# A change to a kernel

A Trainium2 kernel in raw Bass. Each change is traced through the code before it is run; then its result is given, and at the end why.

## The inputs

From the reference program:

~~~python
D_MODEL = 2048
BATCH = 1
SEQ = 256
DEPTH = 2
D_MIX = D_MODEL
RET_HEADS = 4
RET_DIM = D_MIX // 4
RET_HEAD_DIM = RET_DIM // RET_HEADS
RET_CHUNK = 128
ROPE_BASE = 10000.0
HG_HEADS = 4
HG_DIM = D_MIX // 4
HG_HEAD_DIM = HG_DIM // HG_HEADS
HG_CHUNK = 64
M_DIM = D_MIX - RET_DIM - HG_DIM
M_HEAD_DIM = 64
M_HEADS = M_DIM // M_HEAD_DIM
M_GROUPS = 2
M_STATE = 128
M_CONV = 4
M_CHUNK = 128
M_CONV_DIM = M_DIM + 2 * M_GROUPS * M_STATE
D_FF = 4 * D_MODEL
DEEPNORM_ALPHA = (2 * DEPTH) ** 0.25
DEEPNORM_BETA = (8 * DEPTH) ** -0.25
LN_EPS = 1e-5
RMS_EPS = 1e-6
N_ADA = 6
IN_SPLITS = (RET_DIM, RET_DIM, RET_DIM, RET_DIM,
             HG_DIM, HG_DIM, HG_DIM, HG_DIM,
             M_DIM, M_CONV_DIM, M_HEADS)
IN_COLS = 4 * RET_DIM + 4 * HG_DIM + M_DIM + M_CONV_DIM + M_HEADS
kernel_name = "hymba_style_ret_hgrn2_ssd_deepnorm_adaln"
_drawn_inputs = setup_inputs
def setup_inputs(seed: int = 0) -> dict:
    key = jax.random.key(seed)
    ks = jax.random.split(key, 20)
    f32 = jnp.float32
    nrm = lambda k, shp, s: jax.random.normal(k, shp, f32) * s
    dt0 = jnp.exp(jax.random.uniform(ks[12], (DEPTH, M_HEADS), f32, math.log(1e-3), math.log(1e-1)))
    return {
        "x": nrm(ks[0], (BATCH, SEQ, D_MODEL), 1.0),
        "c": nrm(ks[1], (BATCH, D_MODEL), 1.0),
        "positions": jnp.tile(jnp.arange(SEQ, dtype=jnp.int32)[None], (BATCH, 1)),
        "lb_logits": nrm(ks[2], (DEPTH, HG_DIM), 0.1),
        "w_in": nrm(ks[3], (DEPTH, D_MODEL, IN_COLS), D_MODEL ** -0.5),
        "w_out": nrm(ks[4], (DEPTH, D_MIX, D_MODEL), D_MIX ** -0.5 * DEEPNORM_BETA),
        "w_ada": nrm(ks[5], (DEPTH, D_MODEL, N_ADA * D_MODEL), 0.3 * D_MODEL ** -0.5),
        "b_ada": nrm(ks[6], (DEPTH, N_ADA * D_MODEL), 0.02),
        "ln_g": 1.0 + nrm(ks[7], (DEPTH, 2, D_MODEL), 0.02),
        "ln_b": nrm(ks[8], (DEPTH, 2, D_MODEL), 0.02),
        "hg_norm_w": 1.0 + nrm(ks[9], (DEPTH, HG_DIM), 0.02),
        "m_conv_w": nrm(ks[10], (DEPTH, M_CONV, M_CONV_DIM), M_CONV ** -0.5),
        "m_conv_b": nrm(ks[11], (DEPTH, M_CONV_DIM), 0.02),
        "m_dt_bias": dt0 + jnp.log(-jnp.expm1(-dt0)),
        "m_a_log": jnp.log(jax.random.uniform(ks[13], (DEPTH, M_HEADS), f32, 1.0, 16.0)),
        "m_d": 1.0 + nrm(ks[14], (DEPTH, M_HEADS), 0.02),
        "m_norm_w": 1.0 + nrm(ks[15], (DEPTH, M_DIM), 0.02),
        "w1": nrm(ks[16], (DEPTH, D_MODEL, D_FF), D_MODEL ** -0.5),
        "w2": nrm(ks[17], (DEPTH, D_FF, D_MODEL), D_FF ** -0.5 * DEEPNORM_BETA),
    }
def setup_inputs(seed=0):
    import zlib
    import numpy as np
    out = dict(_drawn_inputs(seed))
    spreads = {}
    factors = {'lb_logits': 5.962, 'hg_norm_w': 8.0, 'm_conv_b': 5.687, 'm_d': 8.0, 'm_norm_w': 7.327}
    for name, (base, spread) in spreads.items():
        noise = np.random.default_rng([zlib.crc32(name.encode()), seed]).standard_normal(out[name].shape)
        drawn = base * np.exp(spread * noise) if base else spread * noise
        out[name] = __import__('jax').numpy.asarray(drawn.astype(out[name].dtype))
    for name, factor in factors.items():
        out[name] = (out[name] * factor).astype(out[name].dtype)
    return out
~~~

## The kernel

This version passes the check below. Parts that the changes do not touch are left out, as marked.

~~~python
import math
from contextlib import ExitStack
import numpy as np
import concourse.bass as bass
from concourse import mybir
ALU = mybir.AluOpType
ACT = mybir.ActivationFunctionType
AX = mybir.AxisListType
F32 = mybir.dt.float32
F32R = mybir.dt.float32r
BF16 = mybir.dt.bfloat16
I32 = mybir.dt.int32
ds = bass.ds
P = 128
D = 2048
SEQ = 256
DEPTH = 2
KT = D // P
DFF = 4 * D
IN_COLS = 6672
UW = 1024
RAW_SLOTS, W_SLOTS = 10, 6
PRO_SLOTS = 16
AHEAD = 4
ADA_LAG = 6
NPASS = 25
NUNIT = NPASS * KT
FF0 = 9
TAIL, LAST_TAIL = 4, 6
H_AT = {0: 0, 1: 1, 2: 2, 4: 3, 6: 4, 8: 5, 10: 6, 12: 7}
RES_AT = {4: (0, 0), 5: (0, 1), 7: (1, 0), 8: (1, 1), 10: (2, 0), 11: (2, 1), 14: (3, 0), 15: (3, 1)}
BY_POOL = [[], []]
GROUPS = 4
ALPHA = (2 * DEPTH) ** 0.25
LN_EPS, RMS_EPS = 1e-5, 1e-6
ADA_SEQ = [0, 1, 2, 3, 6, 7, 8, 9, 4, 5, 10, 11, 12, 13, 14, 15, 18, 19, 20, 21, 16, 17, 22, 23]
ADA_POS = {q: s for s, q in enumerate(ADA_SEQ)}
ADA_PLAN = [[(6, 0, 18), (7, 19, 34), (8, 35, 50), (9, 75, 92), (4, 93, 106), (5, 107, 134),
# ... lines 39 to 41 left out
ADA_AT = [{}, {}]
ADA_DUE = [{due: q for q, _, due in plan} for plan in ADA_PLAN]
# ... lines 44 to 48 left out
OUT_ORDER = [4, 5, 6, 7, 0, 1, 2, 3] + list(range(8, 16))
TWO_PI = 2 * math.pi
# ... lines 51 to 53 left out
MAGIC = 1.5 * 2.0 ** 23
K_ID, K_TRI, K_DG = 0, 128, 128 + 384
K_KEEP = K_DG + 1024
K_ML = K_KEEP
K_LM, K_FREQ = K_ML + 9 * 128, K_ML + 9 * 128 + 1024
K_ALL = K_FREQ + 64
T_C, T_HGW, T_CB, T_MNW, T_CW, T_LB, T_LNG, T_LNB = 192, 208, 216, 240, 256, 352, 360, 408
def constants():
# ... lines 62 to 82 left out
    k[:, K_FREQ:K_FREQ + 64] = np.float32(1.0) / (np.float32(10000.0) ** expo)
    return k
def hybrid_trunk(nc, x, c, positions, lb_logits, w_in, w_out, w_ada, b_ada, ln_g, ln_b, hg_norm_w,
                 m_conv_w, m_conv_b, m_dt_bias, m_a_log, m_d, m_norm_w, w1, w2, consts, out):
    with ExitStack() as ctx:
        place = {"at": (nc.sbuf_base + 63) // 64 * 64}
        def sb(name, shape, dt=F32, at=None):
            size = int(np.prod(shape[1:])) * (2 if dt == BF16 else 4)
            if at is None:
                at = place["at"]
                place["at"] += (size + 31) // 32 * 32
            t = nc.alloc_sbuf_tensor_at(name, shape, dt, offset=at)
            return t
        base = place["at"]
        X = sb("X", [P, 2, D])
        DIAG = sb("DIAG", [P, P], at=place["at"])
# ... lines 99 to 105 left out
        RAW = sb("RAW", [P, RAW_SLOTS, UW])
        WL = sb("WL", [P, RAW_SLOTS, UW], F32R, at=raw_at)
        WH = sb("WH", [P, W_SLOTS, UW], F32R)
        ADR = sb("ADR", [P, 2, UW])
        ACC = sb("ACC", [P, UW])
        K = sb("K", [P, K_KEEP])
        MLR = sb("MLR", [P, 9 * P], F32R)
        LM = sb("LM", [P, 8 * P], BF16)
        COS = sb("COS", [P, 2, 64])
        SIN = sb("SIN", [P, 2, 64])
        PT = sb("PT", [P, 456])
        ADA = sb("ADA", [P, DEPTH * 96])
        CT = sb("CT", [P, KT])
        LBT = sb("LBT", [P, DEPTH * 4])
        OML = sb("OML", [P, DEPTH * 4])
        MD = sb("MD", [P, DEPTH * 16])
        DTB = sb("DTB", [16, DEPTH])
        NA = sb("NA", [16, DEPTH])
        SC = sb("SC", [P, 2, KT])
        SH = sb("SH", [P, 2, KT])
        IDR = sb("IDR", [16, 16], F32R)
# ... lines 127 to 135 left out
        BN = sb("BN", [P, 2, 4, 6])
        MV = sb("MV", [P, 2, 2])
        NMR = sb("NMR", [P, 2])
        EPS = sb("EPS", [P, 1])
        RV = sb("RV", [P, 8])
        RR = sb("RR", [P, 8])
        RA = sb("RA", [P, 8])
        SSQ = sb("SSQ", [P, 8])
        DTC = sb("DTC", [P, 2, 2, 16])
        CROSSK = sb("CROSSK", [P, P])
        IDLE = sb("IDLE", [P, 4])
        ACT_IDLE = sb("ACT_IDLE", [P, 1])
        SM = sb("SM", [P, P])
        SX = sb("SX", [P, P])
        w_at = place["at"]
        KB = 1024
        def W(name, kb, shape, dt=F32):
            return sb(name, shape, dt, at=w_at + kb * KB)
        XS = W("XS", 0, [P, 2, 1024])
        QT = W("QT", 8, [P, 4, SEQ])
        KTt = W("KTt", 12, [P, 4, SEQ])
        LF = W("LF", 16, [P, 2, 512])
        LFh = W("LFh", 16, [P, 2, 512], F32R)
        LFl = W("LFl", 4, [P, 2, 512], F32R)
        V = W("V", 20, [P, 2, 512])
        SG = W("SG", 24, [P, 2, 512])
        MS = W("MS", 28, [P, 8, P])
# ... lines 163 to 166 left out
        E, EQ = E2[:, 0], EQ2[:, 0]
        U = sb("U", [P, 8, SEQ], at=t2h_at + 8 * KB)
        CV = sb("CV", [P, 8, SEQ], at=t2l_at + 8 * KB)
        XD = sb("XD", [P, 2, 1024], at=t2h_at + 8 * KB)
        BU = W("BU", 4, [P, 4, SEQ])
        DTR = W("DTR", 1, [16, SEQ])
        BC = W("BC", 8, [P, 4, SEQ])
        CB2 = W("CB2", 12, [P, 4, SEQ])
        SB = W("SB", 12, [P, 2, 384])
        DTW = [sb(f"DTW{i}", [16, SEQ], at=w_at + (28 + i) * KB) for i in range(4)]
        CUM = sb("CUM", [16, SEQ], at=t2l_at + 14 * KB)
        CUMh = sb("CUMh", [16, SEQ], F32R, at=t2h_at)
        CUMl = sb("CUMl", [16, SEQ], F32R, at=t2h_at + 1 * KB)
        DTT = sb("DTT", [16, SEQ], at=t2l_at + 15 * KB)
        MW = sb("MW", [P, 2, 2, 384], at=t2l_at + 8 * KB)
        QK = W("QK", 20, [P, 2, 1024])
# ... lines 183 to 185 left out
        RSG = W("RSG", 12, [P, 2, 512])
        RQT = sb("RQT", [P, 4, SEQ], at=t2h_at + 8 * KB)
        RKT = sb("RKT", [P, 4, SEQ], at=t2h_at + 12 * KB)
        SR = sb("SR", [P, 4, 384], at=t2l_at + 8 * KB)
        RO = W("RO", 28, [P, 2, 512])
        ZS = W("ZS", 20, [P, 2, 1024])
        JUNK = W("JUNK", 24, [P, 8, P])
        TX = W("TX", 0, [P, 4, SEQ])
        TM = {1: W("TM1", 20, [P, 4, SEQ]), 2: W("TM2", 8, [P, 4, SEQ])}
        TM[3] = TM[2]
        HJ = W("HJ", 0, [P, P])
        LNG = W("LNG", 8, [P, D])
        GB = W("GB", 16, [P, D])
        LNB = W("LNB", 24, [P, D])
        Y4 = W("Y4", 0, [P, 4, 512])
        R, SQ = Y4[:, 0:2, :], Y4[:, 2:4, :]
        PACC = [[ACC, W("ACC2", 24, [P, UW])], [W("ACC3", 28, [P, UW]), W("ACC4", 4, [P, UW])]]
        RAW2 = sb("RAW2", [P, PRO_SLOTS - RAW_SLOTS, UW], at=t2h_at)
        ST = W("ST", 0, [P, 4, P])
        CS = W("CS", 3, [KT, P])
        LMs = W("LMs", 8, [P, 1024])
        FREQ = W("FREQ", 12, [P, 64])
        POSI = sb("POSI", [P, 2], I32, at=w_at + 13 * KB)
        POSF = W("POSF", 14, [P, 2])
        ANG = W("ANG", 16, [P, 2, 64])
        RND = W("RND", 17, [P, 2, 64])
        S2 = W("S2", 18, [P, 2, 64])
        E16 = W("E16", 19, [P, KT])
        LX = W("LX", 20, [P, 8])
        LMX = W("LMX", 21, [P, 4])
        AL = W("AL", 22, [16, DEPTH])
        PB = [ctx.enter_context(nc.psum_tensor(f"PB{i}", [P, 512], F32)) for i in range(8)]
        class Signal:
            def __init__(self, name, per=0, first=0):
                self.sem = ctx.enter_context(nc.semaphore(name))
                self.per, self.first = per, first
            def at(self, layer, count):
                return self.first + layer * self.per + count
        raw_in = [Signal(f"raw_in{i}", 0, 16 * 64 // PRO_SLOTS) for i in range(RAW_SLOTS)]
        raw2_in = [Signal(f"raw2_in{i}") for i in range(PRO_SLOTS - RAW_SLOTS)]
        hi_done = Signal("hi_done", NUNIT)
        lo_done = Signal("lo_done", NUNIT - len(BY_POOL[0]))
        lo_pool = Signal("lo_pool", len(BY_POOL[0]))
        unit_done = Signal("unit_done", NUNIT, W_SLOTS)
        set_free = Signal("set_free", 7)
        ada_in = [Signal(f"ada_in{i}", 16 * 96) for i in range(2)]
        ada_mac = Signal("ada_mac", 192, 64 + 2)
        ada_sum = Signal("ada_sum", 12, 4)
        ada_cols = Signal("ada_cols", 12, 4)
        tail = Signal("tail", 6)
        x_ready = Signal("x_ready", 12, 6)
        x_res = Signal("x_res", 2)
        x_out = Signal("x_out")
        xT = Signal("xT", 16)
        hT_hi = Signal("hT_hi", 32)
        hT_tx = Signal("hT_tx", 32)
        hT_ready = Signal("hT_ready", 32)
        cols_set = Signal("cols_set", 2)
        t2_T = Signal("t2_T", 3)
        t2_hi = Signal("t2_hi", 16)
        t2_ready = Signal("t2_ready", 16)
        rs_in = Signal("rs_in", 5)
        rs_act = Signal("rs_act", 5)
        ln_u = Signal("ln_u")
        ln_diag = Signal("ln_diag")
        ln_w = Signal("ln_w")
        rs_out = Signal("rs_out", 3)
        hg_f = Signal("hg_f", 4)
        hg_k = Signal("hg_k", 1)
        hg_lnf = Signal("hg_lnf", 1)
        hg_logT = Signal("hg_logT", 1)
        hg_log = Signal("hg_log", 1)
        hg_lo = Signal("hg_lo", 1)
        hg_x = Signal("hg_x", 8)
        hg_e = Signal("hg_e", 8)
        hg_eq = Signal("hg_eq", 8)
# ... lines 262 to 329 left out
            def __init__(self, eng, sig):
                self.eng, self.sig, self.n = eng, sig, 0
            def __call__(self, ins):
                ins.then_inc(self.sig.sem, 1)
                self.n += 1
                self.eng.wait_ge(self.sig.sem, self.n)
# ... lines 336 to 344 left out
        ident = K[:, K_ID:K_ID + P]
        ones = K[:, K_TRI + P:K_TRI + P + 1]
        ones_all = K[:, K_TRI + P:K_TRI + 2 * P]
        HG_X, HG_X1, HG_S, HG_M = [2, 5, 8, 11], [3, 6, 9, 12], [6, 9, 12, 15], [7, 10, 13, 15]
        HG_O = [(2, 8), (2, 11), (2, 14), (3, 4), (3, 8), (3, 11), (3, 14), (4, 4)]
        CONV = [(3, 4), (3, 5), (3, 7), (3, 8), (3, 10), (3, 11), (3, 13), (3, 14)]
        HG_EARLY = (1, 5)
        M_CUM, M_ARG = [3, 4, 5, 6, 7, 8, 10, 11], [4, 5, 6, 7, 8, 9, 11, 12]
        M_MUL, M_Y = [5, 6, 7, 8, 9, 10, 12, 13], [6, 7, 8, 9, 11, 12, 13, 14]
        def ada_bank(n):
            return 1 if n < 2 * KT else 3
        def width(p):
            return 528 if p == 3 else UW
        def bank(p, b):
            return PB[4 * (p % 2) + b]
        def work(p, b):
            return PB[4 * (1 - p % 2) + b]
        def is_gate(q):
            return q % 12 // 2 in (2, 5)
        def cols_at(layer, q):
            return ADA_POS[12 * layer + q] + 1
        def ada_arrived(a):
            return ada_in[a % 2].sem, 16 * ((a - 64) // 2 + 1)
        def ada_added(a):
            return a + 1 + 2
        def pro_slot(a):
            i = a % PRO_SLOTS
            return (RAW[:, i, :], raw_in[i].sem) if i < RAW_SLOTS else (RAW2[:, i - RAW_SLOTS, :],
                                                                        raw2_in[i - RAW_SLOTS].sem)
        def by_pool(layer, n):
            return n in BY_POOL[layer]
        def lo_ready(layer, n):
            before = sum(u <= n for u in BY_POOL[layer])
            if by_pool(layer, n):
                return lo_pool.sem, lo_pool.at(layer, before)
            return lo_done.sem, lo_done.at(layer, n + 1 - before)
        def raw_slot(layer, n):
            return (layer * NUNIT + n) % RAW_SLOTS
        def raw_landed(layer, n):
            return raw_in[0].first + 16 * ((layer * NUNIT + n) // RAW_SLOTS + 1)
        def wh_slot(layer, n):
            return (layer * NUNIT + n) % W_SLOTS
        def unit_width(n):
            return width(n // KT) if n < FF0 * KT else UW
        def bc(ap, shape):
            return ap.broadcast_to(shape)
        block = ctx.enter_context(nc.Block())
        @block.sync
        def _(sp):
            def ada_load(a):
                q, k = divmod(a, 16)
                if a >= 64 + 2:
                    sp.wait_ge(ada_mac.sem, ada_added(a - 2))
                row, col = ADA_SEQ[q] // 12 * D + k * P, ADA_SEQ[q] % 12 * UW
                sp.dma_start(ADR[:, a % 2, :], w_ada_r[row:row + P, col:col + UW]).then_inc(ada_in[a % 2].sem, 16)
            def raw_load(layer, n, src):
                slot = raw_slot(layer, n)
                if layer == 0 and n < RAW_SLOTS:
                    sp.wait_ge(ada_mac.sem, 2 + 64 - PRO_SLOTS + n + 1)
                else:
                    sp.wait_ge(unit_done.sem, unit_done.at(layer, n + 1) - RAW_SLOTS)
                w = src.shape[1]
                sp.dma_start(RAW[:, slot, 0:w], src).then_inc(raw_in[slot].sem, 16)
# ... lines 408 to 413 left out
            for layer in range(DEPTH):
                for p in range(FF0):
                    for kt in range(KT):
                        n = p * KT + kt
# ... lines 418 to 424 left out
                for g in range(GROUPS):
                    for m in range(4 * KT):
                        s, kt = divmod(m, KT)
                        n = FF0 * KT + g * 64 + m
                        if s < 2:
                            src = w1_r[ds(layer * D + kt * P, P), ds(g * D + s * UW, UW)]
# ... lines 431 to 442 left out
        def _(pool):
# ... lines 444 to 450 left out
            pool.wait_ge(pro_x.sem, 16)
            pool.memset(NMR[:, :], 0.0).then_inc(x_ready.sem, 6)
            pool.wait_ge(ada_mac.sem, 64 + 2)
            for dst, src in ((LMs[:, :], consts[:, K_LM:K_LM + 1024]), (MLR[:, :], consts[:, K_ML:K_LM]),
                             (K[:, K_DG:], consts[:, K_DG:K_KEEP])):
                pool.dma_start(dst, src).then_inc(pro_k.sem, 16)
            def add_y(layer, k, half):
                for b in range(4):
                    r, col = b // 2, half * UW + (b % 2) * 512
                    pool.wait_ge(gated.sem, gated.at(layer, k + b + 1))
                    xc = X[:, r, col:col + 512]
                    pool.tensor_tensor(xc, xc, Y4[:, b, :], ALU.add).then_inc(x_add.sem, 1)
            def load_ln(layer, s):
                pool.dma_start(LNG[:, :], ln_g_r[ds(layer * 2 + s, 1), :].squeeze(0).partition_broadcast(P)
                               ).then_inc(ln_gb_in.sem, 16)
                pool.dma_start(LNB[:, :], ln_b_r[ds(layer * 2 + s, 1), :].squeeze(0).partition_broadcast(P)
                               ).then_inc(ln_gb_in.sem, 16)
            def load_gate_bias(layer, s, half):
                pool.dma_start(GB[:, half * UW:(half + 1) * UW],
                               b_ada[ds(layer, 1), (2 + 3 * s) * D + half * UW:(2 + 3 * s) * D + (half + 1) * UW
                                     ].squeeze(0).partition_broadcast(P)).then_inc(gb_in[half].sem, 16)
            for layer in range(DEPTH):
                for p in range(FF0):
                    for kt in range(KT):
                        at, n = (p, kt), p * KT + kt
# ... lines 476 to 520 left out
        def _(act):
# ... lines 522 to 550 left out
            act.activation(AL[:, :], AL[:, :], ACT.Exp).then_inc(pro_act.sem, 1)
            act.wait_ge(pro_dve.sem, 1)
            act.activation(LX[:, :], LX[:, :], ACT.Exp).then_inc(pro_act.sem, 1)
            act.wait_ge(pro_dve.sem, 2)
            act.activation(SIN[:, :, :], ANG[:, :, :], ACT.Sin).then_inc(pro_act.sem, 1)
            act.activation(S2[:, :, :], ANG[:, :, :], ACT.Sin, scale=0.5).then_inc(pro_act.sem, 1)
            def hi_split(layer, n):
                w, k = unit_width(n), raw_slot(layer, n)
                act.wait_ge(raw_in[k].sem, raw_landed(layer, n))
                act.wait_ge(unit_done.sem, unit_done.at(layer, n + 1) - W_SLOTS)
                act.activation(WH[:, wh_slot(layer, n), 0:w], RAW[:, k, 0:w], ACT.Copy).then_inc(hi_done.sem, 1)
            def t_out(tt_, src, k, dst, hi_sig, scale, bias):
                for j in range(2):
                    s = scale[:, j:j + 1] if scale is not None else 1.0
                    b = bias[:, j:j + 1] if bias is not None else 0.0
                    cols = src[:, j * SEQ:(j + 1) * SEQ]
                    act.activation(tt_[:, (k + j) % 4, :], cols, ACT.Identity, bias=b, scale=s)
                    act.activation(dst[:, j, :], cols, ACT.Identity, bias=b, scale=s).then_inc(hi_sig.sem, 1)
            def h_tiles(layer, s, b):
                if b == 0:
                    act.wait_ge(cols_set.sem, cols_set.at(layer, s + 1))
                act.wait_ge(xT.sem, xT.at(layer, 8 * s + b + 1))
                for j in range(2):
                    kt = 2 * b + j
                    cols = work(s * FF0, b % 4)[:, j * SEQ:(j + 1) * SEQ]
                    bias, scale = SH[:, s, kt:kt + 1], SC[:, s, kt:kt + 1]
                    act.activation(HTh[:, kt, :], cols, ACT.Identity, bias=bias, scale=scale).then_inc(hT_hi.sem, 1)
                    if kt >= 4:
                        act.wait_ge(hT_ready.sem, hT_ready.at(layer, 16 * s + kt - 3))
                    act.activation(TX[:, kt % 4, :], cols, ACT.Identity, bias=bias, scale=scale
                                   ).then_inc(hT_tx.sem, 1)
            def t2_chunk(layer, which, p, banks, kt0, count0, weights=None):
                act.wait_ge(t2_T.sem, t2_T.at(layer, which))
                for i, b in enumerate(banks):
                    kt, k = kt0 + 2 * i, count0 + 2 * i
                    if k >= 6:
                        act.wait_ge(t2_ready.sem, t2_ready.at(layer, k - 2))
                    t_out(TM[which], work(p, b), k, T2h[:, kt:kt + 2, :], t2_hi,
                          None if weights is None else weights[:, 2 * i:2 * i + 2], None)
            def rsqrt(layer, k, cols):
                act.wait_ge(rs_in.sem, rs_in.at(layer, k))
                act.activation(RA[:, 0:cols], RV[:, 0:cols], ACT.Sqrt).then_inc(rs_act.sem, 1)
            def ln_sqrt(count, r0, r1):
                act.wait_ge(rs_in.sem, count)
                act.activation(RA[:, r0:r1], MV[:, r0:r1, 1], ACT.Sqrt, bias=EPS[:, 0:1]).then_inc(rs_act.sem, 1)
            def scale_ln(layer, s):
                act.wait_ge(ln_gb_in.sem, ln_gb_in.at(layer, 32 * (s + 1)))
                act.activation(LNG[:, :], LNG[:, :], ACT.Copy, scale=ALPHA)
                act.activation(LNB[:, :], LNB[:, :], ACT.Copy, scale=ALPHA).then_inc(ln_scaled.sem, 1)
            def next_split(layer, n):
                if n < NUNIT:
                    hi_split(layer, n)
                elif layer + 1 < DEPTH:
                    hi_split(layer + 1, n - NUNIT)
            def layer_norm(layer, s, n):
                for m in range(n - 2, n + 1):
                    next_split(layer, m)
                if 2 * layer + s + 1 < 2 * DEPTH:
                    ln_sqrt(rs_in.at(layer, 4 + s), 0, 2)
                else:
                    for r in range(2):
                        ln_sqrt(rs_in.at(layer, 4 + s + r), r, r + 1)
                if 2 * layer + s + 1 < 2 * DEPTH:
                    h_tiles(layer + s, 1 - s, 0)
                next_split(layer, n + 1)
# ... lines 616 to 644 left out
            def conv_tap3(layer, p, src, dst, first, count):
                act.wait_ge(set_free.sem, set_free.at(layer, p + 1))
                for j in range(count):
                    t = first + j
                    act.activation(dst[:, j, :], src[:, j, :], ACT.Identity, bias=cCB[:, t:t + 1],
                                   scale=cCW[:, 3, t:t + 1]).then_inc(cv_in.sem, 1)
            def hg_out(layer, i, p):
                h, t = divmod(i, 2)
                act.wait_ge(hg_o.sem, hg_o.at(layer, i + 1))
                o = work(p, 2)[:, 0:P]
                act.activation(LF[:, t, h * P:(h + 1) * P], o, ACT.Copy)
                act.activation(HJ[:, :], o, ACT.Square, accum_out=SSQ[:, t * 4 + h:t * 4 + h + 1]
                               ).then_inc(hg_oe.sem, 1)
# ... lines 658 to 663 left out
            for layer in range(DEPTH):
                for p in range(FF0):
                    for kt in range(KT):
                        n = p * KT + kt
                        if W_SLOTS <= n + AHEAD < FF0 * KT + 2:
                            hi_split(layer, n + AHEAD)
                        at = (p, kt)
# ... lines 671 to 777 left out
                        if at == (7, 7):
                            t2_chunk(layer, 3, 7, (0, 1, 2, 3), 8, 8, cMNW)
                layer_norm(layer, 0, FF0 * KT + AHEAD)
                for g in range(GROUPS):
                    def relu_square(s, b):
                        k, kt = g * 8 + 4 * s + b, 8 * s + 2 * b
                        if b == 0:
                            act.wait_ge(unit_done.sem, unit_done.at(layer, KT * (FF0 + g * 4 + s + 1)))
                            act.wait_ge(x_add.sem, x_add.at(layer, 8 + g * 8))
                        if s or b >= 2:
                            act.wait_ge(ff_sq.sem, ff_sq.at(layer, k - 1))
                        act.activation(R[:, b % 2, :], bank(FF0 + s, b)[:, :], ACT.Relu).then_inc(ff_relu.sem, 1)
                        act.wait_ge(ff_relu.sem, ff_relu.at(layer, k + 1))
                        act.activation(T2h[:, kt:kt + 2, :], R[:, b % 2, :], ACT.Square).then_inc(ff_hi.sem, 1)
                    for m in range(4 * KT):
                        s, kt = divmod(m, KT)
                        n = FF0 * KT + g * 64 + m
                        if (g or m + AHEAD >= W_SLOTS) and n + AHEAD < NUNIT + 2:
                            next_split(layer, n + AHEAD)
                        if g == 0 and s == 0 and kt % 2 == 0 and kt < 14:
# ... lines 798 to 804 left out
        def _(dve):
            link = Order(dve, order["dve"])
            tt, ts, stt = dve.tensor_tensor, dve.tensor_scalar, dve.scalar_tensor_tensor
            def ada_mul(a):
                q, k = divmod(a, 16)
                w = ADR[:, a % 2, :]
                dve.wait_ge(*ada_arrived(a))
                if k == 0:
                    dve.wait_ge(ada_sum.sem, q)
                    ins = ts(ACC[:, :], w, CT[:, 0:1], None, ALU.mult)
                else:
                    dve.wait_ge(ada_mac.sem, ada_added(a - 1))
                    ins = stt(ACC[:, :], w, CT[:, k:k + 1], ACC[:, :], ALU.mult, ALU.add)
                ins.then_inc(ada_mac.sem, 1)
            def ada_out(sum_count, col, bank_ap):
                dve.wait_ge(ada_sum.sem, sum_count)
                tt(ADA[:, ds(col, 8)], bank_ap[:, 0:8], PT[:, ds(col, 8)], ALU.add).then_inc(ada_cols.sem, 1)
            def gate_out(q, p):
                layer, s, half = q // 12, q % 12 // 6, q % 2
                dve.wait_ge(ada_sum.sem, ADA_POS[q] + 1)
                dve.wait_ge(gb_in[half].sem, gb_in[half].at(layer, 16 * (s + 1)))
                for h in range(2):
                    gb = GB[:, half * UW + h * 512:half * UW + (h + 1) * 512]
                    ins = stt(gb, work(p, 2 + h)[:, :], 1.0, gb, ALU.add, ALU.add)
                ins.then_inc(ada_cols.sem, 1)
            def conditioning_out(q, p, b):
                if is_gate(q):
                    gate_out(q, p)
                else:
                    ada_out(ADA_POS[q] + 1, q * 8, work(p, b))
            def layer_cols(layer):
                dve.tensor_copy(cHGW[:, :], PT[:, ds(layer * 4 + T_HGW, 4)])
                dve.tensor_copy(cCB[:, :], PT[:, ds(layer * 12 + T_CB, 12)])
                dve.tensor_copy(cMNW[:, :], PT[:, ds(layer * 8 + T_MNW, 8)])
                dve.tensor_copy(cCW[:, :, :], PT[:, ds(layer * 48 + T_CW, 48)])
                dve.tensor_copy(cLB[:, :], LBT[:, ds(layer * 4, 4)])
                dve.tensor_copy(cOML[:, :], OML[:, ds(layer * 4, 4)])
                dve.tensor_copy(cMD[:, :], MD[:, ds(layer * 16, 16)])
                dve.tensor_copy(cDTB[:, :], DTB[:, ds(layer, 1)])
                dve.tensor_copy(cNA[:, :], NA[:, ds(layer, 1)])
# ... lines 845 to 860 left out
            def tables_end():
                dve.wait_ge(pro_act.sem, 5)
                ts(NA[:, :], AL[:, :], -1.0, None, ALU.mult)
                link(tt(LMX[:, :], LX[:, 0:4], LX[:, 4:8], ALU.add))
                link(dve.reciprocal(LMX[:, :], LMX[:, :]))
                dve.memset(LBT[:, 0:4], 0.0)
                link(tt(LBT[:, 4:8], LX[:, 4:8], LMX[:, :], ALU.mult))
                ts(OML[:, :], LBT[:, :], -1.0, 1.0, ALU.mult, ALU.add)
                link(tt(S2[:, :, :], S2[:, :, :], S2[:, :, :], ALU.mult))
                link(ts(COS[:, :, :], S2[:, :, :], -2.0, 1.0, ALU.mult, ALU.add))
# ... lines 871 to 896 left out
            def lo_split(layer, n):
                w, k = unit_width(n), raw_slot(layer, n)
                dve.wait_ge(hi_done.sem, hi_done.at(layer, n + 1))
                tt(WL[:, k, 0:w], RAW[:, k, 0:w], WH[:, wh_slot(layer, n), 0:w].bitcast(F32),
                   ALU.subtract).then_inc(lo_done.sem, 1)
            def t_lo(tt_, hi_sig, hi_count, k, hi, lo, ready):
                dve.wait_ge(hi_sig.sem, hi_count)
                tt(lo, tt_[:, k % 4, :], hi.bitcast(F32), ALU.subtract).then_inc(ready.sem, 1)
            def h_lo(layer, s, b):
                for kt in (2 * b, 2 * b + 1):
                    t_lo(TX, hT_tx, hT_tx.at(layer, 16 * s + kt + 1), kt, HTh[:, kt, :], HTl[:, kt, :], hT_ready)
            def t2_chunk(layer, which, kt0, count0, n):
                for i in range(n):
                    t_lo(TM[which], t2_hi, t2_hi.at(layer, count0 + i + 1), count0 + i, T2h[:, kt0 + i, :],
                         T2l[:, kt0 + i, :], t2_ready)
            def newton(count, var, eps, rr, ra):
                dve.wait_ge(rs_act.sem, count)
                link(dve.reciprocal(rr, ra))
                link(stt(ra, var, eps, rr, ALU.add, ALU.mult))
                link(stt(ra, ra, -0.5, rr, ALU.mult, ALU.mult))
                return stt(rr, ra, 1.5, rr, ALU.add, ALU.mult)
            def rms(layer, k, cols, width_):
                ts(RV[:, 0:cols], SSQ[:, 0:cols], 1.0 / width_, RMS_EPS, ALU.mult, ALU.add).then_inc(rs_in.sem, 1)
                newton(rs_act.at(layer, k), RV[:, 0:cols], 0.0, RR[:, 0:cols], RA[:, 0:cols]).then_inc(rs_out.sem, 1)
            def row_stats(layer, adds):
                dve.wait_ge(x_add.sem, adds)
                for r in range(2):
                    for ch in range(2):
                        dve.bn_stats(BN[:, r, ch, :], X[:, r, ch * 512:(ch + 1) * 512])
# ... lines 926 to 941 left out
            def rstd(count, r0, r1):
                link(newton(count, MV[:, r0:r1, 1], LN_EPS, RR[:, r0:r1], RA[:, r0:r1]))
            def norm(r, c0, c1):
                xc = X[:, r, c0:c1]
                ts(xc, xc, MV[:, r, 0:1], RR[:, r:r + 1], ALU.subtract, ALU.mult).then_inc(x_ready.sem, 1)
            def next_lo(layer, n):
                if n < NUNIT:
                    lo_split(layer, n)
                else:
                    lo_split(layer + 1, n - NUNIT)
# ... lines 952 to 968 left out
                def scaled(r, ch):
                    xc = X[:, r, ch * 512:(ch + 1) * 512]
                    tt(xc, xc, LNG[:, ch * 512:(ch + 1) * 512], ALU.mult).then_inc(ln_u.sem, 1)
                def row_rstd(r):
                    rstd(rs_act.at(layer, 5 + r), r, r + 1)
                    link(stt(NMR[:, r:r + 1], MV[:, r, 0:1], -1.0, RR[:, r:r + 1], ALU.mult, ALU.mult))
                def rest(ch):
                    xc, cols = X[:, 0, ch * 512:(ch + 1) * 512], slice(ch * 512, (ch + 1) * 512)
                    stt(xc, xc, RR[:, 0:1], LNB[:, cols], ALU.mult, ALU.add).then_inc(ln_mul.sem, 1)
                def finish(ch):
                    xc, cols = X[:, 0, ch * 512:(ch + 1) * 512], slice(ch * 512, (ch + 1) * 512)
                    dve.wait_ge(ln_mul.sem, ch + 1)
                    stt(xc, LNG[:, cols], NMR[:, 0:1], xc, ALU.mult, ALU.add).then_inc(x_out.sem, 1)
                def finish_low(ch):
                    xc = X[:, 1, ch * 512:(ch + 1) * 512]
                    dve.wait_ge(ln_w.sem, ch + 1)
                    stt(xc, xc, RR[:, 1:2], work(p, ch)[:, :], ALU.mult, ALU.add).then_inc(x_out.sem, 1)
# ... lines 986 to 1014 left out
            def residual(layer, s, ch, part):
                cols = slice(ch * 512, (ch + 1) * 512)
                xc = X[:, :, cols]
                if part == 0:
                    dve.wait_ge(xT.sem, xT.at(layer, 8 * s + 2 * ch + 2))
                    dve.wait_ge(ln_scaled.sem, 2 * layer + s)
                    link(tt(xc, xc, bc(LNG[:, cols].unsqueeze(1), [P, 2, 512]), ALU.mult))
                else:
                    ins = tt(xc, xc, bc(LNB[:, cols].unsqueeze(1), [P, 2, 512]), ALU.add)
                    if ch == 3:
                        ins.then_inc(x_res.sem, 1)
            def gate_y(layer, p, k, half, passes, gate):
                dve.wait_ge(unit_done.sem, passes)
                dve.wait_ge(ada_cols.sem, cols_at(layer, gate))
                if k:
                    dve.wait_ge(x_add.sem, x_add.at(layer, k))
                for b in range(4):
                    col = half * UW + (b % 2) * 512
                    tt(Y4[:, b, :], bank(p, b)[:, :], GB[:, col:col + 512], ALU.mult).then_inc(gated.sem, 1)
            def sub_layer_cols(layer, s):
                a0, li = layer * 96 + 48 * s, 2 * layer + s - 1
                dve.wait_ge(ada_cols.sem, cols_at(layer, 3 + 6 * s))
                sc, sh, shift = SC[:, s, :], SH[:, s, :], ADA[:, ds(a0, 16)]
                if li < 0:
                    ts(sc, ADA[:, ds(a0 + 16, 16)], 1.0, None, ALU.add)
                    dve.tensor_copy(sh, shift).then_inc(cols_set.sem, 1)
                else:
                    link(ts(sc, ADA[:, ds(a0 + 16, 16)], 1.0, None, ALU.add))
                    link(tt(sh, sc, PT[:, T_LNB + 16 * li:T_LNB + 16 * li + 16], ALU.mult))
                    tt(sh, sh, shift, ALU.add)
                    tt(sc, sc, PT[:, T_LNG + 16 * li:T_LNG + 16 * li + 16], ALU.mult).then_inc(cols_set.sem, 1)
            def conv(layer, src, dst, j, t, last):
                dve.wait_ge(cv_in.sem, cv_in.at(layer, t + 1))
                for tap in (2, 1, 0):
                    sh = 3 - tap
                    ins = stt(dst[:, j, sh:SEQ], src[:, j, 0:SEQ - sh], cCW[:, tap, t:t + 1], dst[:, j, sh:SEQ],
                              ALU.mult, ALU.add)
                    if tap:
                        link(ins)
                if last:
                    ins.then_inc(cv_done.sem, 1)
            def hg_mask(layer, i, p):
                dve.wait_ge(hg_s.sem, hg_s.at(layer, i + 1))
                for b in range(2):
                    ins = tt(MS[:, 4 * b:4 * b + 4, :], work(p, 2 + b)[:, :].rearrange("p (l i) -> p l i", i=P),
                             LM[:, b * 512:(b + 1) * 512].rearrange("p (l i) -> p l i", i=P), ALU.mult)
                ins.then_inc(hg_ms.sem, 1)
                dve.wait_ge(hg_ms.sem, hg_ms.at(layer, i + 1))
                if i:
                    dve.wait_ge(hg_o.sem, hg_o.at(layer, i))
                link(tt(MS[:, 0:4, :], MS[:, 0:4, :], MS[:, 4:8, :], ALU.add))
                link(tt(MS[:, 0:2, :], MS[:, 0:2, :], MS[:, 2:4, :], ALU.add))
                tt(SM[:, :], MS[:, 0, :], MS[:, 1, :], ALU.add).then_inc(hg_sm.sem, 1)
# ... lines 1068 to 1075 left out
            for layer in range(DEPTH):
                for p in range(FF0):
                    for kt in range(KT):
                        n = p * KT + kt
                        at = (p, kt)
                        if (layer or n + AHEAD >= W_SLOTS) and n + AHEAD < FF0 * KT + 2:
                            lo_split(layer, n + AHEAD)
                        if p == 0 and kt % 2 == 0 and kt < 14:
# ... lines 1084 to 1243 left out
                        if at == (8, 8):
                            row_stats(layer, x_add.at(layer, 4))
                layer_norm(layer, 0, 8, 4, unit_done.at(layer, KT * FF0), 5, FF0 * KT + AHEAD)
                for g in range(GROUPS):
                    for m in range(4 * KT):
                        s, kt = divmod(m, KT)
                        n = FF0 * KT + g * 64 + m
                        if n + AHEAD < (NUNIT + 2 if layer + 1 < DEPTH else NUNIT):
                            next_lo(layer, n + AHEAD)
# ... lines 1253 to 1261 left out
                        if n - 2 in ADA_DUE[layer]:
                            q = ADA_DUE[layer][n - 2]
                            conditioning_out(q, FF0 + s, 3)
                        for a in ADA_AT[layer].get(n, ()):
                            ada_mul(a)
                        if s in (1, 2) and 1 <= kt <= 4:
                            b = kt - 1
                            dve.wait_ge(ff_relu.sem, ff_relu.at(layer, g * 8 + 4 * (s - 1) + b + 1))
                            if s == 2 or b >= 2:
                                dve.wait_ge(ff_ready.sem, ff_ready.at(layer, g * 8 + 4 * (s - 1) + b - 1))
                            stt(SQ[:, b % 2, :], bank(FF0 + s - 1, b)[:, :], 0.0, R[:, b % 2, :], ALU.max, ALU.mult
                                ).then_inc(ff_sq.sem, 1)
                        if s in (1, 2) and 2 <= kt <= 5:
# ... lines 1275 to 1280 left out
                        if m == 1:
                            if g > 0:
                                gate_y(layer, FF0 + 3, g * 8 + 4, 1, unit_done.at(layer, KT * (g * 4 + FF0)), 11)
                        if m == 49:
                            gate_y(layer, FF0 + 2, g * 8 + 8, 0, unit_done.at(layer, KT * (g * 4 + FF0 + 3)), 10)
                        if m == 58:
                            if g > GROUPS - 2:
                                row_stats(layer, x_add.at(layer, 36))
                if layer + 1 < DEPTH:
                    layer_norm(layer, 1, FF0 + 3, 36, unit_done.at(layer, KT * NPASS), 11, NUNIT + AHEAD)
                else:
                    last_layer_norm(layer, FF0 + 3, 36, unit_done.at(layer, KT * NPASS), 11)
        @block.tensor
        def _(pe):
            mm, tr = pe.matmul, pe.transpose
            def ada_sums(mac_count, bank_ap):
                pe.wait_ge(ada_mac.sem, mac_count)
                for i in range(8):
                    ins = mm(bank_ap[:, i:i + 1], ACC[:, i * P:(i + 1) * P], ones, start=True, stop=True)
                ins.then_inc(ada_sum.sem, 1)
            def gate_sums(mac_count, p):
                pe.wait_ge(ada_mac.sem, mac_count)
                for h in range(2):
                    ins = mm(work(p, 2 + h)[:, :], ones_all, ACC[:, h * 512:(h + 1) * 512], start=True, stop=True)
                ins.then_inc(ada_sum.sem, 1)
            def conditioning_sums(q, p, b):
                if is_gate(q):
                    gate_sums(16 * (ADA_POS[q] + 1) + 2, p)
                else:
                    ada_sums(16 * (ADA_POS[q] + 1) + 2, work(p, b))
            pe.wait_ge(pro_c.sem, 16 * 2)
            tr(PB[0][:, 0:KT], CS[:, :], ident[0:KT, 0:KT]).then_inc(pro_cT.sem, 1)
            pe.wait_ge(pro_st.sem, 16 * 10)
            for j, rows in enumerate((P, P, 104, 96)):
                at = min(j * P, T_LNG)
                ins = tr(PB[1][:, at:at + rows], ST[0:rows, j, :], ident[0:rows, 0:rows])
            ins.then_inc(pro_T.sem, 1)
            def x_transpose(layer, s, b):
                if b >= 4:
                    pe.wait_ge(hT_tx.sem, hT_tx.at(layer, 16 * s + 2 * (b - 4) + 2))
                for r in range(2):
                    pe.wait_ge(x_ready.sem, x_ready.at(layer, 6 * s + (r + 1 if b == 0 else 4 if b < 4 else 6)) - 6)
                    for j in range(2):
                        kt = 2 * b + j
                        ins = tr(work(s * FF0, b % 4)[:, j * SEQ + r * P:j * SEQ + (r + 1) * P],
                                 X[:, r, kt * P:(kt + 1) * P], ident)
                ins.then_inc(xT.sem, 1)
            for q in range(4):
                if q:
                    pe.wait_ge(ada_cols.sem, q)
                else:
                    pe.wait_ge(pro_in.sem, 16 * 6)
                if q == 3:
                    pe.wait_ge(ada_mac.sem, 60 + 2)
                    for b in range(4):
                        x_transpose(0, 0, b)
                pe.wait_ge(ada_mac.sem, 16 * (q + 1) + 2)
                for i in range(8):
                    cols = slice(i * P, (i + 1) * P)
                    even, odd = PACC[q % 2]
                    ins = mm(PB[3][:, i:i + 1], even[:, cols], ones, start=True, stop=q == 3)
                    if q < 3:
                        ins = mm(PB[3][:, i:i + 1], odd[:, cols], ones, start=False, stop=True)
                ins.then_inc(ada_sum.sem, 1)
            def first_unit(layer, s, n, p, kt, first, last):
                pe.wait_ge(*lo_ready(layer, n))
                slot = (wh_slot(layer, n), raw_slot(layer, n))
                for i, (a, w) in enumerate(((HTh, WH), (HTh, WL), (HTl, WH))):
# ... lines 1349 to 1427 left out
            def hg_output(layer, i, p):
                h, t = divmod(i, 2)
                cols = slice(h * P, (h + 1) * P)
                pe.wait_ge(hg_sm.sem, hg_sm.at(layer, i + 1))
                o = work(p, 2)[:, 0:P]
                ins = mm(o, SM[:, :], V[:, t, cols], start=True, stop=(t == 0))
                if t == 1:
                    pe.wait_ge(hg_sx.sem, hg_sx.at(layer, (i + 1) // 2))
                    ins = mm(o, SX[:, :], V[:, 0, cols], start=False, stop=True)
                ins.then_inc(hg_o.sem, 1)
            def rows_to_t2(src, bank_of, n):
                for j in range(n):
                    for r in range(2):
                        ins = tr(bank_of(j // 2)[:, (j % 2) * SEQ + r * P:(j % 2) * SEQ + (r + 1) * P],
                                 src[:, r, j * P:(j + 1) * P], ident)
                ins.then_inc(t2_T.sem, 1)
            for layer in range(DEPTH):
                for p in range(FF0):
                    kind = "bc" if p == 3 else "cols" if p in (0, 2) else "rows"
                    if p == 1:
                        pe.wait_ge(hT_tx.sem, hT_tx.at(layer, 16))
                    if p >= 2:
                        pe.wait_ge(set_free.sem, set_free.at(layer, p - 1))
# ... lines 1451 to 1465 left out
                    for kt in range(KT):
                        n = p * KT + kt
                        at = (p, kt)
                        if n - 3 in ADA_DUE[layer]:
                            pe.wait_ge(ada_cols.sem, ADA_POS[ADA_DUE[layer][n - 3]] + 1)
                        if p == 0 and kt in H_AT and (layer or H_AT[kt] >= 4):
                            x_transpose(layer, 0, H_AT[kt])
                        if at == (1, 8):
                            pe.wait_ge(hg_lnf.sem, hg_lnf.at(layer, 1))
                            for h in range(4):
                                for t in range(2):
                                    ins = tr(work(1, t)[:, h * P:(h + 1) * P], E[:, 2 * h + t, :], ident)
                            ins.then_inc(hg_logT.sem, 1)
                        if p in (2, 3) and kt in HG_X:
# ... lines 1480 to 1491 left out
                        if at == (4, 8):
                            pe.wait_ge(cv_act.sem, cv_act.at(layer, 1))
                            pe.wait_ge(hg_oe.sem, hg_oe.at(layer, 8))
                            for r in range(2):
                                for j in range(8):
                                    ins = tr(work(4, 2 * r + j // 4)[:, (j % 4) * P:(j % 4 + 1) * P],
                                             U[:, j, r * P:(r + 1) * P], ident)
                                ins.then_inc(xs_T.sem, 1)
# ... lines 1500 to 1552 left out
                        if at == (6, 3):
                            pe.wait_ge(set_free.sem, set_free.at(layer, 6))
                            pe.wait_ge(r_rot.sem, r_rot.at(layer, 2))
                            for w in range(2):
                                for h in range(4):
                                    for t in range(2):
                                        c0 = w * 512 + h * P
                                        ins = tr(work(6, 2 * w + h // 2)[:, (h % 2) * SEQ + t * P:
                                                                         (h % 2) * SEQ + (t + 1) * P],
                                                 QK[:, t, c0:c0 + P], ident)
# ... lines 1563 to 1591 left out
                        if p == 0:
                            first_unit(layer, 0, n, p, kt, kt == 0, kt == KT - 1)
                        elif p < 8 or kt < KT - TAIL:
                            unit(layer, n, n, p, lk, left, kind, kt == 0, kt == KT - 1)
                        elif kt == KT - 1:
# ... lines 1597 to 1610 left out
                for g in range(GROUPS):
                    for m in range(4 * KT):
                        s, kt = divmod(m, KT)
                        p = FF0 + s
                        if kt == 0:
                            if s == 0:
# ... lines 1617 to 1621 left out
                            if s == 1:
                                pe.wait_ge(hT_tx.sem, hT_tx.at(layer, 32))
                        if g == 0 and s == 0 and kt in H_AT:
                            x_transpose(layer, 1, H_AT[kt])
# ... lines 1626 to 1629 left out
                        if g == 0 and s == 0:
                            first_unit(layer, 1, FF0 * KT + m, p, kt, kt == 0, kt == KT - 1)
                        elif g < GROUPS - 1 or m < 64 - ends:
                            unit(layer, g * 64 + FF0 * KT + m, m, p, kt, left, "cols" if s < 2 else "rows",
                                 kt == 0, kt == KT - 1)
                        elif m == 63:
                            last_units(layer, 1, range(NUNIT - ends, NUNIT), p, range(KT - ends, KT))
                        n = FF0 * KT + g * 64 + m
                        if n in ADA_DUE[layer]:
                            if s == 0:
# ... lines 1640 to 1651 left out
            for ch in range(4):
                mm(work(FF0 + 3, ch)[:, :], ident, LNB[:, ch * 512:(ch + 1) * 512], start=True, stop=False)
            pe.wait_ge(ln_diag.sem, 1)
            for ch in range(4):
                mm(work(FF0 + 3, ch)[:, :], DIAG[:, :], LNG[:, ch * 512:(ch + 1) * 512], start=False, stop=True
                   ).then_inc(ln_w.sem, 1)
_INS = ["x", "c", "positions", "lb_logits", "w_in", "w_out", "w_ada", "b_ada", "ln_g", "ln_b", "hg_norm_w",
        "m_conv_w", "m_conv_b", "m_dt_bias", "m_a_log", "m_d", "m_norm_w", "w1", "w2"]
def kernel(**inputs):
# ... lines 1661 to 1665 left out
    for name in _INS + ["consts"]:
        a = constants() if name == "consts" else np.ascontiguousarray(inputs[name])
        arrays[f"in_{name}"] = a
        args.append(nc.dram_tensor(f"in_{name}", a.shape, mybir.dt.from_np(a.dtype), kind="ExternalInput").ap())
    args.append(nc.dram_tensor("out_0", (1, SEQ, D), F32, kind="ExternalOutput").ap())
# ... lines 1671 to 1674 left out
~~~

## The check

Each version is built for the chip and then run in the instruction-level simulator with its race detector on. The run must end, and the outputs must be finite and agree with the reference within bounds. A version can fail by a data race, a semaphore race, a deadlock, NaN or inf, wrong values, a read of memory that it has not written, or a refusal by the build. The simulator fills memory that was never written with NaN and refuses most reads of bytes that still belong to an earlier tile.

## Change 1, to the kernel above

~~~diff
--- before.py
+++ after.py
@@ -237,6 +237,7 @@
         x_res = Signal("x_res", 2)
         x_out = Signal("x_out")
         xT = Signal("xT", 16)
+        xT_first = Signal("xT_first", 2)
         hT_hi = Signal("hT_hi", 32)
         hT_tx = Signal("hT_tx", 32)
         hT_ready = Signal("hT_ready", 32)
@@ -363,6 +364,8 @@
             return q % 12 // 2 in (2, 5)
         def cols_at(layer, q):
             return ADA_POS[12 * layer + q] + 1
+        def x_bank(layer, s, kt):
+            return work(s * FF0, 3 if kt == 1 and (layer or s) else kt // 2 % 4)
         def ada_arrived(a):
             return ada_in[a % 2].sem, 16 * ((a - 64) // 2 + 1)
         def ada_added(a):
@@ -569,10 +572,13 @@
             def h_tiles(layer, s, b):
                 if b == 0:
                     act.wait_ge(cols_set.sem, cols_set.at(layer, s + 1))
-                act.wait_ge(xT.sem, xT.at(layer, 8 * s + b + 1))
+                if b == 0:
+                    act.wait_ge(xT_first.sem, xT_first.at(layer, s + 1))
                 for j in range(2):
+                    if b or j:
+                        act.wait_ge(xT.sem, xT.at(layer, 8 * s + b + 1))
                     kt = 2 * b + j
-                    cols = work(s * FF0, b % 4)[:, j * SEQ:(j + 1) * SEQ]
+                    cols = x_bank(layer, s, kt)[:, j * SEQ:(j + 1) * SEQ]
                     bias, scale = SH[:, s, kt:kt + 1], SC[:, s, kt:kt + 1]
                     act.activation(HTh[:, kt, :], cols, ACT.Identity, bias=bias, scale=scale).then_inc(hT_hi.sem, 1)
                     if kt >= 4:
@@ -1318,12 +1324,16 @@
             def x_transpose(layer, s, b):
                 if b >= 4:
                     pe.wait_ge(hT_tx.sem, hT_tx.at(layer, 16 * s + 2 * (b - 4) + 2))
-                for r in range(2):
-                    pe.wait_ge(x_ready.sem, x_ready.at(layer, 6 * s + (r + 1 if b == 0 else 4 if b < 4 else 6)) - 6)
-                    for j in range(2):
+                if b == 3 and (layer or s):
+                    pe.wait_ge(hT_tx.sem, hT_tx.at(layer, 16 * s + 2))
+                pe.wait_ge(x_ready.sem, x_ready.at(layer, 6 * s + (2 if b == 0 else 4 if b < 4 else 6)) - 6)
+                for j in range(2):
+                    for r in range(2):
                         kt = 2 * b + j
-                        ins = tr(work(s * FF0, b % 4)[:, j * SEQ + r * P:j * SEQ + (r + 1) * P],
+                        ins = tr(x_bank(layer, s, kt)[:, j * SEQ + r * P:j * SEQ + (r + 1) * P],
                                  X[:, r, kt * P:(kt + 1) * P], ident)
+                    if b == 0 and j == 0:
+                        ins.then_inc(xT_first.sem, 1)
                 ins.then_inc(xT.sem, 1)
             for q in range(4):
                 if q:
~~~

### Trace

**Step 1. The hunks.**
1. `xT_first = Signal("xT_first", 2)`: one new semaphore, two increments per layer, starting from 0.
2. `x_bank(layer, s, kt)`: selects a work bank, which is 3 for kt = 1 unless layer and s are both 0, and `kt // 2 % 4` otherwise.
3. `h_tiles` (ACT): for b = 0, j = 0 the wait becomes `xT_first`. All other tiles wait on `xT`. The source bank comes from `x_bank`.
4. `x_transpose` (PE): the loops over r and j are swapped, the `x_ready` wait for b = 0 becomes a single wait for 2, b = 3 gets a wait on `hT_tx`, the destination comes from `x_bank`, and `xT_first` is incremented after kt = 0.

**Step 2. Do the `xT_first` values line up?**
Every `x_transpose` call with b = 0 increments once, on the tr for j = 0, r = 1. The calls in order are (0,0), (0,1), (1,0), (1,1), so the counts reach 1, 2, 3, 4. ACT waits on `xT_first.at(layer, s + 1)`, which is `layer*2 + s + 1`: 1, 2, 3, 4. From `layer_norm`, `h_tiles(layer + s, 1 - s, 0)` gives (0,1) → 2, (1,0) → 3 and (1,1) → 4. Only PE increments it, one instruction per call, in program order, so no two increments can satisfy one wait interchangeably.

The per-b increment `ins.then_inc(xT.sem, 1)` remains after both loops. For b = 0 the last `ins` is the j = 1, r = 1 tr, a different instruction from the one that carries `xT_first`. The 16 per layer of `xT` still holds, and `residual`, which waits on `8*s + 2*ch + 2`, still sees complete pairs of transposes before it writes X.

**Step 3. Does ACT read what PE wrote?**
- b = 0, j = 0, kt = 0: both sides use bank 0, columns 0 to 255. The four-byte tr outputs for r = 0 and r = 1 fill 0 to 127 and 128 to 255. The increment sits on the second, and the tensor engine page of the Trainium skill states that matmuls complete in program order, so both halves are written.
- b = 0, j = 1, kt = 1: both sides use bank 3, columns 256 to 511, in the later calls; for (0,0) it is bank 0. ACT waits on `xT.at(layer, 8*s + 1)`, which arrives with the last tr.
- b = 1, kt = 2, 3: bank 1 on both sides. b = 3, kt = 6, 7: bank 3. b = 7, kt = 14, 15: bank 3.

All producer and consumer indices match.

**Step 4. In (0,0), can ACT read bank 0 for kt = 0 while PE still writes kt = 1 into bank 0?**
There `xT_first` comes before the kt = 1 transposes, and both tiles share PB[4]. A PE write and an ACT read of one bank at once is a collision, so the order must come from elsewhere. `h_tiles` for b = 0 first waits on `cols_set.at(0, 1)`. DVE raises that in `sub_layer_cols(0, 0)`, after `ada_cols` has reached `cols_at(0, 3)` = `ADA_POS[3] + 1` = 4. In the prologue PE runs the four x transposes under `if q == 3`, and only afterwards issues the q = 3 sums whose last matmul raises `ada_sum` to 4. The fourth `ada_cols` is an `ada_out` that follows that sum.

Thus `cols_set` follows all of b = 0 to 3 through sum, `ada_cols` and the scale columns. The four-argument count agrees with `range(4)`. The shared bank in this call is ordered by `cols_set`.

**Step 5. In the other calls, does anything hold the new early target bank when kt = 1 is written?**
For s = 1, `work(9, 3)` = PB[3], the accumulator of pass 8, column block b = 3. `quarter` reads it on DVE and raises `gated`; DVE itself then adds it into X and raises `x_add`. Row statistics, the root and `norm` need the complete rows, and `norm` raises `x_ready`. The PE wait for b = 0 is now on count 2, which the old code reached at r = 1, so row 1, where b = 3 belongs, has been normalised in its first 256 columns. The PB[3] read is over.

For layer 1, s = 0, `work(0, 3)` = PB[7]. Pass 11 accumulates there, and `gate_y` at m = 49 reads it; the same chain to `x_ready` through `x_add` 36 closes it. The inner order of DVE's `layer_norm` is left out, but `row_stats` waits on `x_add` and `norm` uses MV and RR.

**Step 6. Can conditioning use bank 3 between the new early write and its ACT read?**
`conditioning_out(q, FF0 + s, 3)` reads `work(.., 3)`. In pass 12 that is PB[7], read at n = due + 2 in the DVE program, hence before the DVE `norm` that releases PE. In pass 9 it is PB[3]: a due value of 144 would put it beside kt = 1's tile. The visible plan reaches `(5, 107, 134)`, and each visible entry spans 14 to 28 units, its start and its due value counted, so a successor starting at 135 would fall due past 144. The rest of `ADA_PLAN` and the PE lines at that place are left out. Nothing printed puts a sum there.

**Step 7. Is bank 3 reused safely by b = 3, and can that wait hang?**
PE reaches b = 3 at kt = 4 and waits on `hT_tx.at(layer, 16*s + 2)`. That is the TX activation of kt = 1, after its HTh activation; ACT is strict FIFO, so both reads of bank 3 are finished. Then kt = 6 and 7 overwrite it. For b = 4 the wait is again 2, covering bank 0's kt = 0; for b = 7 it is 8, covering kt = 6 and 7.

To raise 2, ACT needs `cols_set`, `xT_first` and `xT` for b = 0. DVE raised `cols_set` before the `norm` that releases PE, PE issued the other two at kt = 0, and kt < 4 has no `hT_ready` wait. No edge returns to b = 3. The wait is skipped in (0,0), where PE runs all four ahead of ACT, as required.

**Step 8. What did the replaced waits protect?**
The old r = 0 wait of 1 is subsumed by 2. For b = 1 to 3 it stays 4, and for later b it stays 6. In the prologue Pool adds 6 once, so `at(0, 2) - 6` = 2 passes.

ACT now writes HTh[0] and TX[0] after `xT_first` instead of `xT`. Earlier PE reads of HTh precede that tr in PE order. TX overlaps Y4; Pool's Y4 reads precede `x_add`, then `x_ready`, then the tr. These hazards remain covered by the same chain.

**Step 9. Legality.**
The tr outputs are fp32 in PSUM, each inside one 2 KiB bank; ACT reads PSUM legally. No SBUF is added. One more semaphore is small growth against the 256 on the core, of which some are reserved.

**Step 10. Forecast.**
No fault follows. The riskiest new access is the early kt = 1 tile in bank 3 and its overwrite by b = 3, closed by `pe.wait_ge(hT_tx.sem, hT_tx.at(layer, 16 * s + 2))`; the shared bank in call (0,0) is closed by the `cols_set` wait. The remaining doubt is a left-out conditioning sum in pass 9. The change is expected to pass.

Verdict before the run: it passes the check (chance of passing: 85 in 100).

### Result

The version passed the check. It also gave the right result on a Trainium2 chip.

## Why change 1 passed

A near version failed with a data race:

~~~text
PsumBankConflict: PSUM bank conflict (core 0): Activation READ(PB0) and the earlier PE WRITE(PB0) both use PSUM bank 0, partitions 0-31, and nothing orders them: the earlier instruction is PE instruction #2601 and engine Activation is only synchronized with PE instructions through #2599.
Prior Instruction I-13721 :  PE Matmult out=[dt.float32@PB0_set+384:[[512, 128], [1, 128]]] in=[dt.float32@K_60_set:[[1536, 128], [1, 128]], dt.float32@X_49_set+2176:[[4096, 128], [1, 128]]] start_tensor_calc=True stop_tensor_calc=True is_transpose=True tile_size=(128, 128) tile_position=(0, 0)  update:S[xT]++1
[cut]
~~~

From that version to this one:

~~~diff
--- before.py
+++ after.py
@@ -365,4 +365,6 @@
         def cols_at(layer, q):
             return ADA_POS[12 * layer + q] + 1
+        def x_bank(layer, s, kt):
+            return work(s * FF0, 3 if kt == 1 and (layer or s) else kt // 2 % 4)
         def ada_arrived(a):
             return ada_in[a % 2].sem, 16 * ((a - 64) // 2 + 1)
@@ -577,5 +579,5 @@
                         act.wait_ge(xT.sem, xT.at(layer, 8 * s + b + 1))
                     kt = 2 * b + j
-                    cols = work(s * FF0, b % 4)[:, j * SEQ:(j + 1) * SEQ]
+                    cols = x_bank(layer, s, kt)[:, j * SEQ:(j + 1) * SEQ]
                     bias, scale = SH[:, s, kt:kt + 1], SC[:, s, kt:kt + 1]
                     act.activation(HTh[:, kt, :], cols, ACT.Identity, bias=bias, scale=scale).then_inc(hT_hi.sem, 1)
@@ -1323,9 +1325,11 @@
                 if b >= 4:
                     pe.wait_ge(hT_tx.sem, hT_tx.at(layer, 16 * s + 2 * (b - 4) + 2))
+                if b == 3 and (layer or s):
+                    pe.wait_ge(hT_tx.sem, hT_tx.at(layer, 16 * s + 2))
                 pe.wait_ge(x_ready.sem, x_ready.at(layer, 6 * s + (2 if b == 0 else 4 if b < 4 else 6)) - 6)
                 for j in range(2):
                     for r in range(2):
                         kt = 2 * b + j
-                        ins = tr(work(s * FF0, b % 4)[:, j * SEQ + r * P:j * SEQ + (r + 1) * P],
+                        ins = tr(x_bank(layer, s, kt)[:, j * SEQ + r * P:j * SEQ + (r + 1) * P],
                                  X[:, r, kt * P:(kt + 1) * P], ident)
                     if b == 0 and j == 0:
~~~

In the later calls ACT reads tile kt = 0 as soon as `xT_first` arrives, while PE still transposes kt = 1. The Trainium skill's PSUM page decides this: two engines may not access one bank and 32-partition quadrant at once, even on disjoint columns.

The near version put both tiles into `work(s * FF0, b % 4)`. Its message names an ACT read of PB0 and PE #2601, whose output starts at `PB0_set+384`, reads `X_49_set+2176` and increments `xT`: the second half of kt = 1 (256 + 128; 2048 + 128). ACT was synchronized only through #2599, likely the transpose carrying `xT_first`, two instructions earlier.

`x_bank` moves kt = 1 to bank 3, on both the writing and the reading side. Bank 3 is also the home of kt = 6 and 7, so `if b == 3 and (layer or s)` makes PE wait for `hT_tx` 2, counted by kt = 1's last read. Omitting that wait alone is not run.

Call (0,0) still shares PB4, but ACT first waits on `cols_set`, which follows the fourth `ada_sum`, issued by PE after those transposes.

The trace in hindsight. The outcome was reached by the right cause: Steps 3 and 5 show kt = 1 in another bank, Step 7 closes its reuse and Step 4 the shared PB4. Step 6 rested on left-out parts of `ADA_PLAN` and on a guess about a successor entry; the passing run settles for the simulator that no conditioning sum collided there. Step 5 relied partly on the unprinted order inside `layer_norm`, and the run found no race there either.

To carry over. When a wait is split so that a reader starts after the first of several PSUM writes, check that the remaining writes go to another bank or are otherwise ordered, and that the bank they move to has a wait before its next writer.
